# A change to a kernel

A Trainium2 kernel in Tile. Each change is traced through the code before it is run; then its result is given, and at the end why.

## The inputs

From the reference program:

~~~python
D_MODEL = 4096
BATCH = 1
SEQ = 256
DEPTH = 1
D_MIX = D_MODEL
D_POOL = D_MIX // 4
D_ATTN = D_MIX // 2
D_SSM = D_MIX - D_POOL - D_ATTN
POOL_WINDOWS = (2, 4, 8, 16)
N_POOL_GROUPS = len(POOL_WINDOWS)
POOL_GROUP = D_POOL // N_POOL_GROUPS
HEAD_DIM = 128
N_HEADS = D_ATTN // HEAD_DIM
Q_BLOCK = 128
SSM_GROUP = 16
N_SSM_GROUPS = D_SSM // SSM_GROUP
SSM_STATE = 64
D_IN = 2 * D_POOL + 4 * D_ATTN + 2 * D_SSM
EPS = 1e-6
kernel_name = "hybrid_pool_stickbreak_s5_parallel"
_SPLIT_SIZES = (D_POOL, D_POOL, D_ATTN, D_ATTN, D_ATTN, D_ATTN, D_SSM, D_SSM)
_SPLIT_OFFSETS = tuple(int(v) for v in np.cumsum(_SPLIT_SIZES)[:-1])
_drawn_inputs = setup_inputs
def setup_inputs(seed: int = 0) -> dict:
    key = jax.random.key(seed)
    ks = jax.random.split(key, 20)
    f32 = jnp.float32
    nrm = lambda k, shape, s: jax.random.normal(k, shape, f32) * s
    n_idx = jnp.arange(SSM_STATE, dtype=f32)
    return {
        "x": jax.random.normal(ks[0], (BATCH, SEQ, D_MODEL), f32),
        "ln_g": 1.0 + nrm(ks[1], (DEPTH, D_MODEL), 0.02),
        "w_in": nrm(ks[2], (DEPTH, D_MODEL, D_IN), D_MODEL ** -0.5),
        "w_pool": nrm(ks[3], (DEPTH, N_POOL_GROUPS, POOL_GROUP, POOL_GROUP), POOL_GROUP ** -0.5),
        "pool_scale": 1.0 + nrm(ks[4], (DEPTH, D_POOL), 0.1),
        "lam_re": -0.5 + nrm(ks[5], (DEPTH, N_SSM_GROUPS, SSM_STATE), 0.01),
        "lam_im": math.pi * n_idx + nrm(ks[6], (DEPTH, N_SSM_GROUPS, SSM_STATE), 0.01),
        "log_dt": jax.random.uniform(ks[7], (DEPTH, N_SSM_GROUPS), f32,
                                     math.log(1e-3), math.log(1e-1)),
        "b_re": nrm(ks[8], (DEPTH, N_SSM_GROUPS, SSM_STATE, SSM_GROUP), (2 * SSM_GROUP) ** -0.5),
        "b_im": nrm(ks[9], (DEPTH, N_SSM_GROUPS, SSM_STATE, SSM_GROUP), (2 * SSM_GROUP) ** -0.5),
        "c_re": nrm(ks[10], (DEPTH, N_SSM_GROUPS, SSM_GROUP, SSM_STATE), (2 * SSM_STATE) ** -0.5),
        "c_im": nrm(ks[11], (DEPTH, N_SSM_GROUPS, SSM_GROUP, SSM_STATE), (2 * SSM_STATE) ** -0.5),
        "d_skip": nrm(ks[12], (DEPTH, D_SSM), 1.0),
        "w_glu": nrm(ks[13], (DEPTH, D_SSM, 2 * D_SSM), D_SSM ** -0.5),
        "b_glu": nrm(ks[14], (DEPTH, 2 * D_SSM), 0.01),
        "branch_g": 1.0 + nrm(ks[15], (DEPTH, D_MIX), 0.02),
        "w_out": nrm(ks[16], (DEPTH, D_MIX, D_MODEL), (2 * DEPTH * D_MIX) ** -0.5),
        "final_g": 1.0 + nrm(ks[17], (D_MODEL,), 0.02),
    }
def setup_inputs(seed=0):
    import zlib
    import numpy as np
    out = dict(_drawn_inputs(seed))
    spreads = {}
    factors = {'ln_g': 4.689,
     'pool_scale': 2.977,
     'lam_re': 64.0,
     'lam_im': 41.112,
     'log_dt': 41.944,
     'b_re': 57.328,
     'b_im': 57.784,
     'c_re': 58.176,
     'c_im': 58.624,
     'b_glu': 29.004,
     'branch_g': 20.529,
     'final_g': 8.168}
    for name, (base, spread) in spreads.items():
        noise = np.random.default_rng([zlib.crc32(name.encode()), seed]).standard_normal(out[name].shape)
        drawn = base * np.exp(spread * noise) if base else spread * noise
        out[name] = __import__('jax').numpy.asarray(drawn.astype(out[name].dtype))
    for name, factor in factors.items():
        out[name] = (out[name] * factor).astype(out[name].dtype)
    return out
~~~

## The kernel

This version passes the check below. Parts that the changes do not touch are left out, as marked.

~~~python
import math
from collections import deque
from contextlib import ExitStack
import numpy as np
import concourse.bacc as bacc
import concourse.bass as bass
import concourse.tile as tile
from concourse import mybir
from concourse.bass_utils import run_bass_kernel_spmd
F32 = mybir.dt.float32
F32R = mybir.dt.float32r
BF16 = mybir.dt.bfloat16
I32 = mybir.dt.int32
AF = mybir.ActivationFunctionType
ALU = mybir.AluOpType
PSUM = bass.MemoryType.PSUM
P = 128
L = 256
D = 4096
KT = D // P
NU = 512
EPS = 1e-6
QS = 128.0 ** -0.5
WINDOWS = (2, 4, 8, 16)
G0 = 2.0 * math.sqrt(2.0 / math.pi)
MAGIC = 12582912.0
LOAD_AHEAD = 4
SPLIT_AHEAD = 2
HELD = 4
RING = 4
RING_OUT = 6
K4 = 6
T4 = 3
SEVEN = (4, 6, 7, 9, 11, 13)
WIDE = 2 * NU
WIDE_KINDS = ("w0", "w1", "w2", "w3")
WARM = 8
SQUARE_AT = (0, 1, 3, 4, 6, 7, 9, 10)
SSM_FROM = 30
SSM_RATE = 1.5
POOL_X, POOL_G, Q0, K0, V0, A_G, S_U, S_G = 0, 1024, 2048, 4096, 6144, 8192, 10240, 11264
IN_ORDER = (
    [("su", S_U + 512 * i) for i in range(2)]
    + [("px", POOL_X + 512 * i) for i in range(2)]
    + [("pg", POOL_G + 512 * i) for i in range(2)]
    + [("sg", S_G + 512 * i) for i in range(2)]
    + [("v", V0), ("q", Q0), ("k", K0)]
    + [("v", V0 + 512), ("q", Q0 + 512), ("k", K0 + 512)]
    + [("q", Q0 + 1024), ("k", K0 + 1024)]
)
LATE_AT = len(IN_ORDER) - 1
WIDE_IN = (
    (("v", V0 + 1024), ("v", V0 + 1536)),
    (("q", Q0 + 1536), ("k", K0 + 1536)),
    (("ag", A_G), ("ag", A_G + 512)),
    (("ag", A_G + 1024), ("ag", A_G + 1536)),
)
GLU_ORDER = (1024, 0, 1536, 512)
OUT_KT = list(range(0, 8)) + list(range(24, 32)) + list(range(8, 24))
OUT_FROM = 24 * 16 + 4 * 4
N_SUB = OUT_FROM + 8 * 16
def body(tc, a, out, ctx):
    nc = tc.nc
    V, S, T, G = nc.vector, nc.scalar, nc.tensor, nc.gpsimd
    ctx.enter_context(tc.manual_schedule(engines={mybir.EngineType.SP}))
    def side_dma(dst, src):
        d = S.dma_start(dst, src)
        tc.add_manual_dep(
            d.ins, state["gate"],
            mybir.DependencyInfo(mybir.DependencyClass.NoSync, mybir.DependencyReason.DATA),
            reason="after the first loads",
        )
    def pool(name, bufs=1, **kw):
        return ctx.enter_context(tc.tile_pool(name=name, bufs=bufs, **kw))
    cp = pool("const")
    xp = pool("xhl")
    wp = pool("stream")
    bp = pool("base")
    dp = pool("kept", space=bass.MemoryType.DRAM)
    psum_ctx = ExitStack()
    pm = psum_ctx.enter_context(tc.tile_pool(name="pmain", bufs=1, space=PSUM))
    pk = psum_ctx.enter_context(tc.tile_pool(name="pside", bufs=1, space=PSUM))
    mid_ctx, rx_ctx, wide_ctx = ExitStack(), ExitStack(), ExitStack()
    mp = mid_ctx.enter_context(tc.tile_pool(name="mid", bufs=1))
    def tt(o, x, y, op):
        V.tensor_tensor(o, x, y, op)
    def ts(o, x, s1, op0, s2=None, op1=None):
        if s2 is None:
            V.tensor_scalar(o, x, s1, None, op0)
        else:
            V.tensor_scalar(o, x, s1, s2, op0, op1)
    def stt(o, x, s, y, op0, op1):
        V.scalar_tensor_tensor(o, x, s, y, op0, op1)
    def act(o, x, f, **kw):
        return S.activation(o, x, f, **kw)
    ident = cp.tile([P, P], F32, name="ident")
    tneg = cp.tile([P, P], F32R, name="tneg")
    oneneg = cp.tile([P, P], F32R, name="oneneg")
    identb = cp.tile([P, P], BF16, name="identb")
    maskb = cp.tile([P, P], BF16, name="maskb")
    prm = cp.tile([P, 72], F32, name="prm")
    rtok = cp.tile([P, 2], F32, name="rtok")
    xt0 = mp.tile([P, 2, L], F32, tag="k4", bufs=K4, name="xt")
# ... lines 104 to 106 left out
    zeros = mp.tile([P, NU], BF16, tag="junk", bufs=1, name="zeros")
    V.memset(zeros, 0.0)
    idle = pk.tile([P, NU], F32, tag="ps", bufs=2, name="ps_i")
# ... lines 110 to 114 left out
    xhl = xp.tile([P, KT, 2, L], F32R, name="xhl")
    def rsqrt_mean(dst, ss, n, mean_over, tp, tag):
        m = tp.tile([P, n], F32, tag=tag, bufs=3, name="rs_m")
        t = tp.tile([P, n], F32, tag=tag, bufs=3, name="rs_t")
        ts(m, ss, 1.0 / mean_over, ALU.mult, EPS, ALU.add)
        act(t, m, AF.Ln)
        act(dst, t, AF.Exp, scale=-0.5)
        tt(t, dst, m, ALU.mult)
        stt(t, t, -0.5, dst, ALU.mult, ALU.mult)
        stt(dst, t, 1.5, dst, ALU.add, ALU.mult)
    wtiles, htiles = {}, {}
    def load_first():
        w = wp.tile([P, 2, NU], F32, tag="w", bufs=LOAD_AHEAD, name="w")
        nc.sync.dma_start(w[:, 0, :], a["ws"][0, :, 0, :])
        nc.sync.dma_start(xt0[:, 1, :], a["xT"][0, :, 1, :])
        nc.sync.dma_start(w[:, 1, :], a["ws"][0, :, 1, :])
        wtiles[0], xtiles[0] = w, xt0
    def load(i):
        ui, s, h = subs[i]
        kind, c, _ = units[ui]
        lent = i % (LOAD_AHEAD + 2) - LOAD_AHEAD
        if lent >= 0 and state["o"] is not None and kind == "out" and c < 3:
            w = state["o"][:, lent, 3 * WIDE:].rearrange("p (k n) -> p k n", k=2)
        elif lent >= 0 and state["lend"] and kind in ("w2", "w3"):
            w = mp.tile([P, 2, NU], F32, tag="u4", bufs=2, name="w")
        else:
            w = wp.tile([P, 2, NU], F32, tag="w", bufs=LOAD_AHEAD, name="w")
        nc.sync.dma_start(w, a["ws"][i])
        wtiles[i] = w
    def hi_lo(dst_hi, dst_lo, src):
        made = act(dst_hi, src, AF.Copy)
        tt(dst_lo, src, dst_hi.bitcast(F32), ALU.subtract)
        return made
    entries = [0]
    def ring():
        if state["rx"] is not None:
            n = entries[0]
            entries[0] += 1
            if n % RING_OUT >= RING:
                return [state["rx"].tile([P, WIDE], F32R, tag=k + "x", bufs=RING_OUT - RING, name=k) for k in ("hi", "lo")]
        return [wp.tile([P, WIDE], F32R, tag=k, bufs=RING, name=k) for k in ("hi", "lo")]
    def seven(i):
        ui, s, h = subs[i]
        return s in sevens_of(*units[ui][:2])
    def sevens_of(kind, c):
        return SEVEN[1:] if (kind, c) == ("out", 0) else SEVEN if kind == "out" or kind in WIDE_KINDS else ()
    def flat(w):
        return w.rearrange("p k n -> p (k n)")
    def split_seven(i):
        b, a = flat(wtiles.pop(i)), flat(wtiles.pop(i + 1))
        b11, b21, b12, b22 = b[:, 0:NU], b[:, NU:], a[:, 0:NU], a[:, NU:]
        t = [bp.tile([P, WIDE], F32, tag="t4", bufs=T4, name="t7") for _ in range(2)]
# ... lines 167 to 177 left out
    def split(i):
# ... lines 179 to 186 left out
        raw = ring()
        for n in (slice(0, NU), slice(NU, WIDE)) if i < 3 else (slice(0, WIDE),):
            made = hi_lo(raw[0][:, n], raw[1][:, n], w[:, n])
        if i == 12:
            state["gate"] = made.ins.name
        htiles[i] = raw
    def mm_seven(i, s, ps, pp, begin, end):
        raw, one, low, high = htiles.pop(i)
        left, right = slice(0, NU), slice(NU, WIDE)
        xa, xb, y = xhl[:, 2 * s], xhl[:, 2 * s + 1], state["s7"][s]
        lo_half, hi_half = slice(0, P), slice(P, L)
        for o, stat, pair, n, start, stop in (
            (pp[0], xa[:, :, lo_half], raw, left, begin, end),
            (ps[0][:, 0, :], xb[:, :, lo_half], raw, right, False, False),
            (ps[0][:, 1, :], y[:, 2], one, left, False, False),
            (pp[1], y[:, 0], low, left, begin, end),
            (pp[3], xa[:, :, hi_half], low, right, begin, end),
            (pp[2], y[:, 1], high, left, begin, end),
            (ps[1][:, 0, :], xb[:, :, hi_half], high, right, False, False),
        ):
            for k, (p, q) in enumerate(((0, 0), (0, 1), (1, 0))):
                T.matmul(o, stat[:, p, :], pair[q][:, n], start=start and k == 0, stop=stop and k == 2, skip_group_check=True)
    def join_seven(pp, o):
        e = [bp.tile([P, 2, NU], F32, tag="t4", bufs=T4, name="e7") for _ in range(2)]
        act(e[0][:, 0, :], pp[0], AF.Copy)
        tt(e[1][:, 0, :], e[0][:, 0, :], pp[2], ALU.add)
        tt(e[0][:, 1, :], e[1][:, 0, :], pp[1], ALU.add)
        tt(e[1][:, 0, :], e[1][:, 0, :], pp[3], ALU.add)
        tt(e[1][:, 1, :], e[1][:, 0, :], pp[1], ALU.add)
        if o is not None:
            for t in range(2):
                tt(o[:, t, :], o[:, t, :], e[t].rearrange("p h m -> p (h m)"), ALU.add)
        return e
    def row_sums(s, xa, xb):
        where = state["rows"]
        t = where.tile([P, 3, P], F32, tag="t", bufs=1, name="ts")
        tt(t[:, 0, :], xa[:, P:L], xb[:, P:L], ALU.add)
        tt(t[:, 1, :], t[:, 0, :], xa[:, 0:P], ALU.subtract)
        tt(t[:, 2, :], xb[:, 0:P], t[:, 1, :], ALU.subtract)
        y = where.tile([P, 3, 2, P], F32R, tag="y%d" % s, bufs=1, name="y7")
        hi_lo(y[:, :, 0, :], y[:, :, 1, :], t)
        state["s7"][s] = y
    def row_difference(xa):
        tt(xa[:, P:L], xa[:, 0:P], xa[:, P:L], ALU.subtract)
    def mm_tok(ps, stat, slots, pair, first, last, toks=(0, 1)):
        hi, lo = pair
        for t in toks:
            sl = slice(t * P, t * P + P)
            for kk, slot in enumerate(slots):
                n = slice(kk * NU, kk * NU + NU)
                begin, end = first and kk == 0, last and kk == 1
                T.matmul(ps[t], stat[:, slot, 0, sl], hi[:, n], start=begin, stop=False, skip_group_check=True)
                T.matmul(ps[t], stat[:, slot, 0, sl], lo[:, n], start=False, stop=False, skip_group_check=True)
                T.matmul(ps[t], stat[:, slot, 1, sl], hi[:, n], start=False, stop=end, skip_group_check=True)
    state = {"s7": {}, "rx": None, "po": None, "o": None, "held": False, "room": 0, "draining": False, "lend": False}
    xtiles = {}
    x_sums = cp.tile([P, 2, 8], F32, name="x_sums")
    def load_x(piece):
        xt = mp.tile([P, 2, L], F32, tag="k4", bufs=K4, name="xt")
        nc.sync.dma_start(xt, a["xT"][piece])
        xtiles[piece] = xt
    def split_x(kt):
        xt = xtiles[kt // 2][:, kt % 2, :]
        act(xhl[:, kt, 0, :], xt, AF.Copy, scale=ln_g[:, kt:kt + 1])
        stt(xhl[:, kt, 1, :], xt, ln_g[:, kt:kt + 1], xhl[:, kt, 0, :].bitcast(F32), ALU.mult, ALU.subtract)
    def load_again(s):
        xs = bp.tile([P, 2, L], F32, tag="t4", bufs=T4, name="xs")
        nc.sync.dma_start(xs, a["xT"][s])
        xtiles[s] = xs
    def sums_of_x(s):
        xs = xtiles.pop(s)
        for j in range(2):
            act(xs[:, j, :], xs[:, j, :], AF.Copy, scale=ln_g[:, 2 * s + j:2 * s + j + 1])
        row_sums(s, xs[:, 0, :], xs[:, 1, :])
        row_difference(xs[:, 0, :])
        hi_lo(xhl[:, 2 * s, 0, P:L], xhl[:, 2 * s, 1, P:L], xs[:, 0, P:L])
    def square_x(piece):
        xr = mp.tile([P, 2, NU], F32, tag="k4", bufs=K4, name="xsq")
        nc.sync.dma_start(xr, a["xr"][piece])
        square_sums(x_sums, xr, piece)
    def norm_x():
        s = cp.tile([P, 2], F32, name="s_x", tag="s_b", bufs=2)
        V.tensor_reduce(s, x_sums, mybir.AxisListType.X, ALU.add)
        rsqrt_mean(rtok, s, 2, D, cp, "rs")
    def log1pexp_parts(z, l):
        act(l, z, AF.Abs)
        act(l, l, AF.Exp, scale=-1.0)
        act(l, l, AF.Ln, bias=1.0)
    def sigmoid_of(z, s):
        log1pexp_parts(z, s)
        stt(s, z, 0.0, s, ALU.min, ALU.subtract)
        act(s, s, AF.Exp)
    def side_bank(name):
        if state["po"] is None:
            return pk.tile([P, 512], F32, tag="ps", bufs=2, name=name)
        state["turn"] = 1 - state["turn"]
        return wide_bank(state["side"] + state["turn"], name)[:, 0, :]
    def wide_bank(j, name):
        return state["po"].tile([P, 2, NU], F32, tag="b%d" % j, bufs=1, name=name)
    def transposed(y, emit):
        for h in range(2):
            ps = side_bank("ps_t")
            for c in range(2):
                for t in range(2):
                    T.transpose(ps[:, (c * 2 + t) * P:(c * 2 + t + 1) * P], y[:, t, (h * 2 + c) * P:(h * 2 + c + 1) * P], ident)
            for c in range(2):
                emit(h * 2 + c, ps[:, c * L:c * L + L])
            yield
    kept = [dp.tile([P, 4, L], F32, name="kept%d" % g) for g in range(6)]
    def keep(g):
        t = mp.tile([P, 4, L], F32, tag="k4", bufs=K4, name="yT")
        def emit(j, ps):
            kt = OUT_KT[4 * g + j]
            act(t[:, j, :], ps, AF.Copy, scale=branch_g[:, kt:kt + 1])
            if j == 3:
                G.dma_start(kept[g], t)
        return emit
    def place(g, t):
        for h in range(2):
            s = 2 * g + h
            if s in SEVEN[1:]:
                row_sums(s, t[:, 2 * h, :], t[:, 2 * h + 1, :])
                row_difference(t[:, 2 * h, :])
        hi_lo(xhl[:, 4 * g:4 * g + 4, 0, :], xhl[:, 4 * g:4 * g + 4, 1, :], t)
    def take_back(g):
        t = mp.tile([P, 4, L], F32, tag="k4", bufs=K4, name="yk")
        nc.sync.dma_start(t, kept[g])
        place(g, t)
    def put(g):
        t = mp.tile([P, 4, L], F32, tag="k4", bufs=K4, name="yT")
        def emit(j, ps):
            kt = OUT_KT[4 * g + j]
            act(t[:, j, :], ps, AF.Copy, scale=branch_g[:, kt:kt + 1])
            if j == 3:
                place(g, t)
        return emit
    def rows_again(s):
        t = bp.tile([P, 2, L], F32, tag="t4", bufs=T4, name="yk")
        G.dma_start(t, kept[s // 2][:, s % 2 * 2:s % 2 * 2 + 2, :])
        row_sums(s, t[:, 0, :], t[:, 1, :])
        row_difference(t[:, 0, :])
        hi_lo(xhl[:, 2 * s, 0, P:L], xhl[:, 2 * s, 1, P:L], t[:, 0, P:L])
    def square_sums(dst, y, n):
        junk = mp.tile([P, 512], BF16, tag="junk", bufs=1, name="junk")
        for t in range(2):
            act(junk, y[:, t, :], AF.Square, accum_out=dst[:, t, n:n + 1])
    def branch_norm(parts, width):
        r = cp.tile([P, 2], F32, name="r_b%d" % width, tag="r_b", bufs=3)
        s = cp.tile([P, 2], F32, name="s_b", tag="s_b", bufs=2)
        V.tensor_reduce(s, parts, mybir.AxisListType.X, ALU.add)
        rsqrt_mean(r, s, 2, width, cp, "rs")
        return r
    def gated(y, r, g1, g2=None):
        for t in range(2):
            stt(y[:, t, :], y[:, t, :], r[:, t:t + 1], g1[:, t, :], ALU.mult, ALU.mult)
        if g2 is not None:
            tt(y, y, g2, ALU.mult)
    pool_sums = cp.tile([P, 2, 2], F32, name="pool_sums")
    ypool = {}
    def pool_unit(u, px):
        yp = mp.tile([P, 2, NU], F32, tag="k4", bufs=K4, name="ypool")
        ypool[u] = yp
        for gg in range(2):
            g = 2 * u + gg
            band = ap.tile([P, 3 * P], F32, tag="band", bufs=1, name="band")
            side_dma(band, a["band"][g])
            wpl = ap.tile([P, 2, L], F32, tag="wpl", bufs=1, name="wpl")
            side_dma(wpl, a["wpl"][g])
            psc = ap.tile([P, L], F32, tag="psc", bufs=1, name="psc")
            side_dma(psc, a["psc"][g:g + 1, :].partition_broadcast(P))
            ps = pk.tile([P, 2, L], F32, tag="ps", bufs=2, name="ps_p")
            for c in range(2):
                cc = slice(gg * L + c * P, gg * L + c * P + P)
                T.matmul(ps[:, c, :], px[:, 0, cc], band[:, 0:L], start=c == 0, stop=False, skip_group_check=True)
                T.matmul(ps[:, c, P:L], px[:, 1, cc], band[:, L:L + P], start=False, stop=True, skip_group_check=True)
            yield
            pT = ap.tile([P, 2, L], F32, tag="pT", bufs=1, name="pT")
            act(pT, ps, AF.Copy)
            ps = pk.tile([P, 2, L], F32, tag="ps", bufs=2, name="ps_p2")
            for t in range(2):
                for c in range(2):
                    T.matmul(ps[:, t, :], pT[:, c, t * P:t * P + P], wpl[:, c, :], start=t == 0 and c == 0, stop=c == 1, skip_group_check=True)
            yield
            tt(yp[:, :, gg * L:gg * L + L], ps, psc.unsqueeze(1).broadcast_to([P, 2, L]), ALU.mult)
# ... lines 371 to 373 left out
    def pool_gate(u, z):
        sg = mp.tile([P, 2, NU], F32, tag="k4", bufs=K4, name="sgm")
        sigmoid_of(z, sg)
        yield
        if u == 0:
            state["r_pool"] = branch_norm(pool_sums, 1024)
        gated(ypool[u], state["r_pool"], z, sg)
        yield
        y = ypool.pop(u)
        yield from transposed(y, keep(u))
    u_parts = [mp.tile([P, 4, L], F32, tag="u4", bufs=2, name="uT") for n in range(2)]
    def uT(ct):
        return u_parts[ct // 4][:, ct % 4, :]
    glu, sgate = {}, {}
    def ssm_params(sp, k):
        raw = sp.tile([P, 3, 32], F32, name="raw")
        nc.sync.dma_start(raw, a["lam"])
        lre, lim, ldt = raw[:, 0, :], raw[:, 1, :], raw[:, 2, :]
        def tmp(n):
            return sp.tile([P, 32], F32, name=n, tag="sm_" + n)
# ... lines 394 to 398 left out
        e1 = sp.tile([P, 32], I32, name="e1")
        e2 = sp.tile([P, 32], I32, name="e2")
        def exact_exp(o, x):
            ts(r, x, 170.0, ALU.min, -170.0, ALU.max)
            ts(n1, r, 1.4426950408889634, ALU.mult, MAGIC, ALU.add)
            ts(n1, n1, MAGIC, ALU.subtract)
            stt(r, n1, -0.693359375, r, ALU.mult, ALU.add)
            stt(r, n1, 2.12194440054690583e-4, r, ALU.mult, ALU.add)
            ts(q, r, 1.0 / 5040.0, ALU.mult)
            for c in (1.0 / 720, 1.0 / 120, 1.0 / 24, 1.0 / 6, 0.5, 1.0):
                stt(q, q, c, r, ALU.add, ALU.mult)
            ts(q, q, 1.0, ALU.add)
            ts(n2, n1, 0.5, ALU.mult, MAGIC, ALU.add)
            ts(n2, n2, MAGIC, ALU.subtract)
            tt(n1, n1, n2, ALU.subtract)
            ts(e1, n1, 127.0, ALU.add, 8388608.0, ALU.mult)
            ts(e2, n2, 127.0, ALU.add, 8388608.0, ALU.mult)
            tt(q, q, e1.bitcast(F32), ALU.mult)
            tt(o, q, e2.bitcast(F32), ALU.mult)
# ... lines 418 to 425 left out
        tt(th, lim, dt, ALU.mult)
        ts(n1, th, 1.0 / math.pi, ALU.mult, MAGIC, ALU.add)
        ts(n1, n1, MAGIC, ALU.subtract)
        stt(r, n1, -3.140625, th, ALU.mult, ALU.add)
        stt(r, n1, -9.67502593994140625e-4, r, ALU.mult, ALU.add)
        stt(r, n1, -(math.pi - 3.140625 - 9.67502593994140625e-4), r, ALU.mult, ALU.add)
        ts(n2, n1, 0.5, ALU.mult, MAGIC, ALU.add)
        ts(n2, n2, MAGIC, ALU.subtract)
        stt(n1, n2, -2.0, n1, ALU.mult, ALU.add)
        tt(n1, n1, n1, ALU.mult)
        ts(n1, n1, -2.0, ALU.mult, 1.0, ALU.add)
        yield
        tt(w, r, r, ALU.mult)
        ts(q, w, 1.0 / math.factorial(13), ALU.mult)
        for c in (11, 9, 7, 5, 3):
            stt(q, q, (-1.0) ** ((c - 1) // 2) / math.factorial(c), w, ALU.add, ALU.mult)
        stt(q, q, 1.0, r, ALU.add, ALU.mult)
        e_re, e_im = k["pw"][:, 0, 0, :], k["pw"][:, 0, 1, :]
        tt(e_im, q, n1, ALU.mult)
        ts(q, w, -1.0 / math.factorial(14), ALU.mult)
        for c in (12, 10, 8, 6, 4, 2):
            stt(q, q, (-1.0) ** (c // 2) / math.factorial(c), w, ALU.add, ALU.mult)
        ts(q, q, 1.0, ALU.add)
        tt(e_re, q, n1, ALU.mult)
        yield
        f_re, f_im = k["f_re"], k["f_im"]
        tt(q, rho, e_re, ALU.mult)
        ts(q, q, 1.0, ALU.subtract)
        tt(w, rho, e_im, ALU.mult)
        tt(n1, lre, lre, ALU.mult)
# ... lines 456 to 480 left out
    def rotate(e, pw, m, ta, tb):
        n = e.shape[1]
        ta, tb = ta[:, :, :, 0:m], tb[:, :, :, 0:m]
        src = e[:, :, :, 0:m]
        tt(ta, src, pw[:, 0, :].unsqueeze(2).unsqueeze(3).broadcast_to([P, n, 2, m]), ALU.mult)
        tt(tb, src, pw[:, 1, :].unsqueeze(2).unsqueeze(3).broadcast_to([P, n, 2, m]), ALU.mult)
        tt(e[:, :, 0, m:2 * m], ta[:, :, 0, :], tb[:, :, 1, :], ALU.subtract)
        tt(e[:, :, 1, m:2 * m], ta[:, :, 1, :], tb[:, :, 0, :], ALU.add)
        yield
    def ssm(sp, wait_u):
        k = {
            "rho": sp.tile([P, 32], F32, name="rho"),
            "f_re": sp.tile([P, 32], F32, name="f_re"),
            "f_im": sp.tile([P, 32], F32, name="f_im"),
            "pw": sp.tile([P, 8, 2, 32], F32, name="pw"),
            "eb": sp.tile([P, 32, 2, 16], F32, name="eb"),
            "ta": sp.tile([P, 512], F32, name="ta"),
            "tb": sp.tile([P, 512], F32, name="tb"),
# ... lines 499 to 501 left out
        for ct in range(8):
# ... lines 503 to 505 left out
            cr = sp.tile([P, 4, 2, 32], F32, tag="cr", bufs=1, name="cr")
            side_dma(cr, a["cbd"][ct])
            cf = sp.tile([P, 4, 2, 32], F32, tag="cf", bufs=1, name="cf")
# ... lines 509 to 515 left out
            for half in range(2):
                et = sp.tile([P, 2, 2, L], F32, tag="et", name="et")
                g2 = slice(4 * ct + 2 * half, 4 * ct + 2 * half + 2)
                V.tensor_copy(et[:, :, :, 0:16], k["eb"][:, g2, :, :])
                for m in range(4, 8):
                    n = 1 << m
                    for j in range(2):
                        c, sn = (pw[:, m, x, 4 * ct + 2 * half + j:4 * ct + 2 * half + j + 1] for x in range(2))
                        tr = sp.tile([P, 2, P], F32, tag="zl"[j] + "g", bufs=1, name="tr")
# ... lines 525 to 528 left out
                u3 = sp.tile([96, 2, L], F32, tag="u3", bufs=1, name="u3")
# ... lines 530 to 533 left out
                b3 = sp.tile([96, 2, 2, P], F32, tag="b3", bufs=1, name="b3")
                side_dma(b3, a["bst"][2 * ct + half])
                u3r = sp.tile([96, 2, L], F32R, tag="u3r", bufs=1, name="u3r")
                b3r = sp.tile([96, 2, 2, P], F32R, tag="b3r", bufs=1, name="b3r")
# ... lines 538 to 542 left out
                for j in range(2):
                    pr = 4 * ct + 2 * half + j
                    ps = pk.tile([P, 2, L], F32, tag="ps", bufs=2, name="ps_bu")
# ... lines 546 to 553 left out
                    s = sp.tile([P, 2, L], F32, tag="s", bufs=4, name="s")
# ... lines 555 to 570 left out
            ps = pk.tile([P, 512], F32, tag="ps", bufs=2, name="ps_y")
# ... lines 572 to 575 left out
            y = sp.tile([P, L], F32, tag="yg", bufs=1, name="y")
            z = sp.tile([P, L], F32, tag="zg", bufs=1, name="z")
            l = sp.tile([P, L], F32, tag="lg", bufs=1, name="l")
            stt(y, uT(ct), d_skip[:, ct:ct + 1], ps[:, 0:L], ALU.mult, ALU.add)
            act(z, y, AF.Square)
            ts(z, z, 0.044715 * G0, ALU.mult, G0, ALU.add)
            tt(z, z, y, ALU.mult)
            sigmoid_of(z, l)
# ... lines 584 to 586 left out
    att_sums = cp.tile([P, 2, 4], F32, name="att_sums")
    def fetch(g, kinds):
        got = []
        for k in kinds:
            t = mp.tile([P, 4, L], F32, tag="k4", bufs=K4, name=k + "t")
            G.dma_start(t, far[k, g])
            got.append(t.rearrange("p (t c) m -> p t (c m)", t=2) if k == "v" else t)
        return got
    def attention(g, vt, qt, kt):
        ao = mp.tile([P, 2, NU], F32, tag="k4", bufs=K4, name="ao")
        for pair in range(2):
            while state["po"] is not None and state["room"] < 7 and not state["draining"]:
                yield
            if state["po"] is None:
                z = pk.tile([P, 4, L], F32, tag="pz", bufs=1, name="ps_z")
            else:
                z = wide_bank(state["side"], "ps_z").rearrange("p h (c m) -> p (h c) m", c=2)
            state["held"] = True
            z0, z1 = z[:, 0:2, :], z[:, 2, :].rearrange("p (c m) -> p c m", c=2)
            for j in range(2):
                h = 2 * pair + j
                T.matmul(z0[:, j, :], kt[:, h, 0:P], qt[:, h, :], start=j == 0, stop=False, skip_group_check=True)
                T.matmul(z1[:, j, :], kt[:, h, P:L], qt[:, h, P:L], start=j == 0, stop=False, skip_group_check=True)
            mb = maskb.unsqueeze(1).broadcast_to([P, 2, P])
            T.matmul(z0[:, :, 0:P], identb, mb, start=False, stop=False, skip_group_check=True)
            T.matmul(z1, identb, mb, start=False, stop=False, skip_group_check=True)
            yield
            zz = z[:, 0:3, :]
            l = apool.tile([P, 3, L], F32, tag="al", bufs=1, name="al")
            log1pexp_parts(zz, l)
            yield
            stt(l, zz, 0.0, l, ALU.max, ALU.add)
            hi = apool.tile([P, 3, L], F32R, tag="ah", bufs=1, name="ah")
            lo = apool.tile([P, 3, L], F32R, tag="ax", bufs=1, name="ax")
            act(hi, l, AF.Copy)
            tt(lo, l, hi.bitcast(F32), ALU.subtract)
            yield
            for part in (hi, lo):
                l1 = part[:, 2, :].rearrange("p (c m) -> p c m", c=2)
                T.matmul(z0, tneg, part[:, 0:2, :], start=False, stop=False, skip_group_check=True)
                T.matmul(z0[:, :, P:L], oneneg, l1, start=False, stop=part is lo, skip_group_check=True)
                T.matmul(z1, tneg, l1, start=False, stop=part is lo, skip_group_check=True)
            yield
            w = apool.tile([P, 3, L], F32, tag="al", bufs=1, name="aw")
            act(w, zz, AF.Exp)
            yield
            if state["po"] is None:
                po = pk.tile([P, 2, 2, P], F32, tag="ps", bufs=2, name="ps_av")
            else:
                po = wide_bank(state["side"] + 1, "ps_av")[:, 0, :].rearrange("p (t c m) -> p t c m", t=2, c=2)
            for j in range(2):
                hs = slice((2 * pair + j) * P, (2 * pair + j) * P + P)
                w1 = w[:, 2, j * P:j * P + P]
                T.matmul(po[:, 0, j, :], w[:, j, 0:P], vt[:, 0, hs], start=j == 0, stop=True, skip_group_check=True)
                T.matmul(po[:, 1, j, :], w[:, j, P:L], vt[:, 0, hs], start=False, stop=False, skip_group_check=True)
                T.matmul(po[:, 1, j, :], w1, vt[:, 1, hs], start=False, stop=True, skip_group_check=True)
            yield
            V.tensor_copy(ao[:, :, pair * L:pair * L + L], po.rearrange("p t c m -> p t (c m)"))
            state["held"] = False
            yield
        square_sums(att_sums, ao, g)
        aout[g] = dp.tile([P, 2, NU], F32, name="kept_a%d" % g)
        G.dma_start(aout[g], ao)
        yield
    def att_gate(u, z):
        sg = mp.tile([P, 2, NU], F32, tag="k4", bufs=K4, name="sgm")
        sigmoid_of(z, sg)
        tt(z, z, sg, ALU.mult)
        yield
        y = mp.tile([P, 2, NU], F32, tag="k4", bufs=K4, name="ya")
        G.dma_start(y, aout[u])
        if u == 0:
            state["r_att"] = branch_norm(att_sums, 2048)
        gated(y, state["r_att"], z)
        yield
        yield from transposed(y, (keep if u < 2 else put)(4 + u))
    cur = {}
    def times_r(z, src):
        for t in range(2):
            act(z[:, t, :], src[t], AF.Copy, scale=rtok[:, t:t + 1])
    def scaled(ps, name):
        z = mp.tile([P, 2, NU], F32, tag="k4", bufs=K4, name=name)
        times_r(z, ps)
        return z
    def scaled_wide(ps, e, h, name):
        z = scaled([ps[t][:, h, :] for t in range(2)], name)
        for t in range(2):
            stt(z[:, t, :], e[t][:, h, :], rtok[:, t:t + 1], z[:, t, :], ALU.mult, ALU.add)
        return z
    far = {}
    def away(kind, n, t):
        far[kind, n] = dp.tile([P, 4, L], F32, name="kept_%s%d" % (kind, n))
        G.dma_start(far[kind, n], t)
    def channels_away(kind, n, z):
        t = mp.tile([P, 4, L], F32, tag="k4", bufs=K4, name=kind + "t")
        yield from channels(z, t, QS if kind == "q" else 1.0)
        away(kind, n, t)
        yield
    def channels(z, dst, scale=1.0):
        for h in range(2):
            ps = side_bank("ps_c")
            for c in range(2):
                for t in range(2):
                    T.transpose(ps[:, (c * 2 + t) * P:(c * 2 + t + 1) * P], z[:, t, (h * 2 + c) * P:(h * 2 + c + 1) * P], ident)
            act(dst[:, 2 * h:2 * h + 2, :], ps.rearrange("p (c m) -> p c m", c=2), AF.Copy, scale=scale)
            yield
    def take_u(z, n):
        def gen():
            yield from channels(z, u_parts[n])
            u_done[0] = 4 * n + 4
        side_q.append(gen())
    ssm_q, side_q = deque(), deque()
    def pump(q, n):
        while q and n > 0:
            try:
                if next(q[0], "end") == "end":
                    q.popleft()
                    continue
            except StopIteration:
                q.popleft()
                continue
            n -= 1
    def drain(q):
        state["draining"] = True
        pump(q, 1 << 30)
        state["draining"] = False
    units = []
    for kind, c in IN_ORDER:
# ... lines 715 to 721 left out
    subs = []
    for ui, (kind, c, nk) in enumerate(units):
        for s in range(nk // 2):
            for h in range(2 if kind == "out" or kind in WIDE_KINDS else 1):
                subs.append((ui, s, h))
    assert len(subs) == N_SUB
# ... lines 728 to 732 left out
    ap = early_ctx.enter_context(tc.tile_pool(name="early", bufs=1))
    sp = ssm_ctx.enter_context(tc.tile_pool(name="ssm", bufs=1, side="right"))
    lp = None
    ep = None
    apool = None
    ssm_q.append(ssm(sp, lambda ct: ct < u_done[0]))
    glu_sums = cp.tile([P, 2, 2], F32, name="glu_sums")
    out_sums = cp.tile([P, 2, 4], F32, name="out_sums")
    def constants():
        nc.sync.dma_start(ident, a["cst"][0])
        for i, dst in ((1, tneg), (2, oneneg), (3, maskb)):
            raw = cp.tile([P, P], F32, name="raw", tag="rb", bufs=1)
            nc.sync.dma_start(raw, a["cst"][i])
            act(dst, raw, AF.Copy)
        V.tensor_copy(identb, ident)
    def start_att():
        nonlocal apool
        drain(side_q)
        early_ctx.close()
        apool = att_ctx.enter_context(tc.tile_pool(name="att", bufs=1, reuse_waits="tile"))
    def start_late():
        drain(ssm_q)
        ssm_ctx.close()
        state["rows"] = ctx.enter_context(tc.tile_pool(name="rows", bufs=1, side="right", reuse_waits="tile"))
    def start_wide():
        drain(side_q)
        psum_ctx.close()
        state["po"] = wide_ctx.enter_context(tc.tile_pool(name="pwide", bufs=1, space=PSUM, reuse_waits="tile"))
        state["turn"] = 0
    def start_rx():
        state["rx"] = rx_ctx.enter_context(tc.tile_pool(name="rx", bufs=1, side="right", reuse_waits="tile"))
        entries[0] = 0
    def start_glu():
        nonlocal lp
        rx_ctx.close()
        state["rx"] = None
        lp = late_ctx.enter_context(tc.tile_pool(name="late", bufs=1, side="right", reuse_waits="tile"))
    def start_end():
        nonlocal ep
        drain(side_q)
        att_ctx.close()
        mid_ctx.close()
        ep = end_ctx.enter_context(tc.tile_pool(name="end", bufs=1, side="right", reuse_waits="tile"))
        state["o"] = ep.tile([P, 2, D], F32, name="o")
    def start_bank(kind, c):
        first = {"w0": 2, "w1": 0, "w2": 0, "w3": 2}.get(kind, c % 2 * 2)
        state["side"] = 2 - first
        return [wide_bank(first + t, "pm") for t in range(2)]
    def products():
        p = [wide_bank(state["side"] + t, "p7") for t in range(2)]
        return [p[j // 2][:, j % 2, :] for j in range(4)]
    def load_rest(n):
        o = state["o"][:, :, n * WIDE:n * WIDE + WIDE]
        for h in range(2):
            G.dma_start(o[:, :, h * NU:h * NU + NU], a["xr"][2 * n + h])
        return o
    def load_fg(n):
        fg = ep.tile([P, WIDE], F32, tag="fg", bufs=1, name="fg")
        nc.sync.dma_start(fg.rearrange("p (h m) -> p h m", h=2), a["fg"][2 * n:2 * n + 2, :].partition_broadcast(P))
        return fg
    def finish(kind, c, n, ps):
        if kind == "su":
            if n == 0:
                state["ps0"] = ps
                return
            take_u(scaled(ps, "suz"), 1)
        elif kind == "px":
            side_q.append(pool_unit(n, scaled(ps, "px")))
        elif kind == "pg":
            side_q.append(pool_gate(n, scaled(ps, "pgz")))
        elif kind == "sg":
            z = scaled(ps, "sgz")
            sgate[n] = dp.tile([P, 2, NU], F32, name="kept_s%d" % n)
            def sgate_gen(z=z, n=n):
                sg = mp.tile([P, 2, NU], F32, tag="k4", bufs=K4, name="sgm")
                sigmoid_of(z, sg)
                yield
                tt(z, z, sg, ALU.mult)
                G.dma_start(sgate[n], z)
                yield
            side_q.append(sgate_gen())
        elif kind == "v":
            cur["v"] = scaled(ps, "vt")
        elif kind in ("q", "k"):
            if n == 2:
                side_q.append(channels_away(kind, n, scaled(ps, kind + "z")))
                return
            t = mp.tile([P, 4, L], F32, tag="k4", bufs=K4, name=kind + "t")
            side_q.append(channels(scaled(ps, kind + "z"), t, QS if kind == "q" else 1.0))
            cur[kind] = t
            if kind == "k":
                if apool is None:
                    start_att()
                side_q.append(attention(n, cur["v"], cur["q"], cur["k"]))
        elif kind == "glu":
            bias = lp.tile([P, NU], F32, tag="bias", bufs=1, name="bias")
            side_dma(bias, a["bgl"][n:n + 1, :].partition_broadcast(P))
            y = bp.tile([P, 2, NU], F32, tag="t4", bufs=T4, name="gl")
            for t in range(2):
                tt(y[:, t, :], ps[t], bias, ALU.add)
            if n % 2 == 0:
                def gate_gen(y=y):
                    sg = bp.tile([P, 2, NU], F32, tag="t4", bufs=T4, name="gs")
                    glu["sg"] = sg
                    sigmoid_of(y, sg)
                    yield
                side_q.append(gate_gen())
            else:
                def val_gen(y=y, n=n):
                    tt(y, y, glu.pop("sg"), ALU.mult)
                    yield
                    square_sums(glu_sums, y, n // 2)
                    yield
                    glu[n // 2] = y
                    if n == 3:
                        r = branch_norm(glu_sums, 1024)
                        for u in range(2):
                            yu, sg = glu.pop(u), sgs[u]
                            for t in range(2):
                                stt(sg[:, t, :], yu[:, t, :], r[:, t:t + 1], sg[:, t, :], ALU.mult, ALU.mult)
                            gates.append(transposed(sg, keep(2 + u)))
                        yield
                sgs = []
                if n == 3:
                    for u in range(2):
                        sgs.append(mp.tile([P, 2, NU], F32, tag="k4", bufs=K4, name="sgb"))
                        G.dma_start(sgs[u], sgate[u])
                side_q.append(val_gen())
        elif kind in WIDE_KINDS:
            e = state["joined"]
            parts = [(k, scaled_wide(ps, e, h, k + "z")) for h, (k, _) in enumerate(WIDE_IN[c])]
            for h, (k, z) in enumerate(parts):
                if k == "v":
                    away("v", 2 + h, z.rearrange("p t (c m) -> p (t c) m", m=L))
                elif k in ("q", "k"):
                    t = mp.tile([P, 4, L], F32, tag="u4", bufs=2, name=k + "t")
                    side_q.insert(h, channels(z, t, QS if k == "q" else 1.0))
                    cur[k] = t
                else:
                    gates.append(att_gate(2 * (c - 2) + h, z))
            if c == 0:
# ... lines 874 to 883 left out
    def split_glu():
        hhl = lp.tile([P, 8, 2, L], F32R, tag="h16", name="hhl")
        for n in range(2):
            hi_lo(hhl[:, 4 * n:4 * n + 4, 0, :], hhl[:, 4 * n:4 * n + 4, 1, :], u_parts[n])
        return hhl
    gates = []
    def gate_step(at, kind=None):
        if at in (-1, 0):
            for g in gates if kind != "w2" else ():
                next(g)
        elif at in (5, 7):
            for _ in gates[0]:
                pass
            gates.pop(0)
    loaded = split_to = 0
    hhl = None
    delayed = []
    for i, (ui, s, h) in enumerate(subs):
        kind, c, nk = units[ui]
        if ui == 1 and s == 0:
            constants()
        if ui == 1 and s in SQUARE_AT:
            square_x(SQUARE_AT.index(s))
        if ui == 1 and s == 12:
            with tc.high_priority():
                norm_x()
                take_u(scaled(state.pop("ps0"), "suz"), 0)
        wide = kind == "out" or kind in WIDE_KINDS
        at = 2 * s + h
        if s == 0 and h == 0:
            if ui == LATE_AT:
                start_late()
            if kind == "w0":
                start_wide()
                start_rx()
            if kind == "glu" and c == 0:
                start_glu()
                hhl = split_glu()
            if kind == "w2":
                drain(side_q)
                late_ctx.close()
# ... lines 925 to 928 left out
            elif kind == "glu":
                state["side"] = 0
                pair = wide_bank(2 + c % 2, "pm")
                ps = [pair[:, t, :] for t in range(2)]
            else:
                ps = [pm.tile([P, NU], F32, tag="c%d" % t, bufs=2, name="pm") for t in range(2)]
        if kind == "out" and (c > 0 and at == 0 or c == 0 and at == 14):
            if c == 0:
                start_end()
            state["o_n"] = load_rest(c)
        while loaded < min(len(subs), i + 1 + LOAD_AHEAD + (2 if state["o"] is not None or kind in ("w2", "w3") else 0)):
            if loaded == 0:
                load_first()
            else:
                if loaded < KT // 2:
                    load_x(loaded)
                load(loaded)
            loaded += 1
        while split_to < min(len(subs), i + 1 + SPLIT_AHEAD):
            split(split_to)
            split_to += 1
        if ui == LATE_AT:
            if s in SEVEN:
                load_again(s)
            if s - 1 in SEVEN:
                sums_of_x(s - 1)
        if kind == "w3" and s in (2, 4, 6, 8, 10, 12) and h == 0:
            take_back(s // 2 - 1)
        rows = hhl if kind == "glu" else xhl
        if seven(i):
            if h == 0:
                if s == sevens_of(kind, c)[0]:
                    assert not state["held"]
                    pp = products()
                mm_seven(i, s, ps, pp, s == sevens_of(kind, c)[0], s == SEVEN[-1])
                if s == SEVEN[-1]:
                    if kind == "out":
                        state["fg"] = load_fg(c)
                    state["joined"] = join_seven(pp, state["o_n"] if kind == "out" else None)
        else:
            pair = htiles.pop(i)
            late = i >= N_SUB - HELD
            into = [ps[t][:, h, :] for t in range(2)] if wide else ps
            mm_tok(into, rows, (2 * s, 2 * s + 1), pair, s == 0, s == nk // 2 - 1, (0,) if late else (0, 1))
            if late:
                delayed.append((s, h, pair))
        if s == nk // 2 - 1 and h == (1 if wide else 0):
            n = nth.get(kind, 0)
            nth[kind] = n + 1
            if (kind, n) != ("out", 3):
                finish(kind, c if kind in WIDE_KINDS else n, n, ps)
            if gates and wide:
                gate_step(-1)
        if kind == "out" and c == 0 and at == 11:
            rows_again(SEVEN[0])
        if not wide and (kind != "glu" or c < 3 or s < 2):
            state["room"] = 7
            pump(side_q, 3)
            if kind == "glu" and (c, s) == (3, 1):
                state["room"] = 0
                while state["held"]:
                    pump(side_q, 1)
        elif wide and gates and at < 31:
            gate_step(at, kind)
        elif wide and 1 <= at < 2 * SEVEN[0]:
            state["room"] = 2 * SEVEN[0] - at
            pump(side_q, 1)
            if at == 2 * SEVEN[0] - 1:
                state["room"] = 0
                while state["held"]:
                    pump(side_q, 1)
        if i >= SSM_FROM:
            want = (i - SSM_FROM) * SSM_RATE
            while ssm_steps[0] < want and ssm_q:
                pump(ssm_q, 1)
                ssm_steps[0] += 1
    o, last, fg = state["o"], state["o_n"], state["fg"]
    sums = cp.tile([P, 2, 2], F32, name="last_sums")
    for t in range(2):
        for h in range(2):
            cols = slice(h * NU, h * NU + NU)
            if t == 1:
                for s, h1, pair in delayed:
                    if h1 == h:
                        mm_tok([None, ps[1][:, h, :]], xhl, (2 * s, 2 * s + 1), pair, False, s == KT // 2 - 1, (1,))
            tt(last[:, t, cols], ps[t][:, h, :], last[:, t, cols], ALU.add)
            act(state["joined"][t][:, h, :], last[:, t, cols], AF.Square, accum_out=sums[:, t, h:h + 1])
        tt(out_sums[:, t, 3:4], sums[:, t, 0:1], sums[:, t, 1:2], ALU.add)
        r = cp.tile([P, 1], F32, name="r_out%d" % t)
        ss = cp.tile([P, 1], F32, name="ss_out%d" % t)
        V.tensor_reduce(ss, out_sums[:, t, :], mybir.AxisListType.X, ALU.add)
        rsqrt_mean(r, ss, 1, D, cp, "rs")
        rows = slice(t * P, t * P + P)
        for at, wide, eng in ((0, 512, V), (512, 512, S), (1024, 1024, V), (2048, 1024, S), (3072, 1024, V)):
            cs = slice(at, at + wide)
            if eng is S:
                act(o[:, t, cs], o[:, t, cs], AF.Copy, scale=r)
            elif at == 3072:
                stt(o[:, t, cs], o[:, t, cs], r, fg, ALU.mult, ALU.mult)
            else:
                ts(o[:, t, cs], o[:, t, cs], r, ALU.mult)
            nc.sync.dma_start(out[rows, cs], o[:, t, cs])
    end_ctx.close()
    rx_ctx.close()
    wide_ctx.close()
def layout(x, ln_g, w_in, w_pool, pool_scale, lam_re, lam_im, log_dt, b_re, b_im, c_re, c_im,
# ... lines 1035 to 1038 left out
    ws = np.empty((N_SUB, P, 2, NU), f)
    at = 0
    def put(w, cols, order):
        nonlocal at
        n = len(order) // 2
        v = w.reshape(-1, P, w.shape[1])[order, :, cols:cols + NU]
        ws[at:at + n] = v.reshape(n, 2, P, NU).transpose(0, 2, 1, 3)
        at += n
    def put_wide(w, order, blocks):
        nonlocal at
        rows = w.reshape(-1, P, w.shape[1])[order]
        for s in range(len(order) // 2):
            for b in blocks:
                ws[at] = rows[2 * s:2 * s + 2, :, b:b + NU].transpose(1, 0, 2)
                at += 1
    for kind, c in IN_ORDER:
        put(w_in, c, list(range(KT)))
# ... lines 1056 to 1060 left out
    for n in range(4):
        put_wide(w_out, OUT_KT, [n * WIDE, n * WIDE + NU])
    assert at == N_SUB
    i = np.arange(P)
    cst = np.zeros((4, P, P), f)
    cst[0] = np.eye(P, dtype=f)
    cst[1] = np.where(i[:, None] >= i[None, :], -1.0, 0.0)
    cst[2] = -1.0
    cst[3] = np.where(i[:, None] >= i[None, :], -1e38, 0.0)
    t = np.arange(L)
    band = np.zeros((4, P, 3 * P), f)
    for g, w in enumerate(WINDOWS):
        inside = (t[:, None] <= t[None, :]) & (t[:, None] > t[None, :] - w)
        m = np.where(inside, 1.0 / np.minimum(t + 1, w)[None, :], 0.0) - np.eye(L)
        band[g, :, 0:L] = m[0:P]
        band[g, :, L:] = m[P:, P:]
    prm = np.concatenate([
        np.asarray(ln_g)[0].reshape(32, P).T, np.asarray(branch_g)[0].reshape(32, P).T,
        np.asarray(d_skip)[0].reshape(8, P).T], axis=1).astype(f)
    def rows(v):
        return np.asarray(v).reshape(32, 2 * 64).T
    lam = np.stack([rows(np.asarray(lam_re)[0]), rows(np.asarray(lam_im)[0]),
                    rows(np.repeat(np.asarray(log_dt)[0][:, None], 64, axis=1))], axis=1).astype(f)
    bst = np.zeros((16, 3, 2, 16, 2, 2, 2, 64), f)
    cbd = np.zeros((8, 2, 64, 4, 2, 2, 16), f)
# ... lines 1086 to 1107 left out
def build(nc, arrays):
    a = {k: nc.dram_tensor("in_" + k, v.shape, mybir.dt.from_np(v.dtype), kind="ExternalInput").ap() for k, v in arrays.items()}
    out = nc.dram_tensor("out", (L, D), F32, kind="ExternalOutput").ap()
    with tile.TileContext(nc, schedule_with_timeline_sim=True) as tc:
        with ExitStack() as ctx:
            body(tc, a, out, ctx)
def kernel(**inputs):
    arrays = layout(**inputs)
    nc = bacc.Bacc("TRN2", target_bir_lowering=False, num_devices=1)
    build(nc, arrays)
    r = run_bass_kernel_spmd(nc, [{"in_" + k: v for k, v in arrays.items()}], core_ids=[0])
    return np.asarray(r.results[0]["out"]).reshape(1, L, D)
~~~

## The check

Each version is built for the chip and then run in the instruction-level simulator with its race detector on. The run must end, and the outputs must be finite and agree with the reference within bounds. A version can fail by a data race, a semaphore race, a deadlock, NaN or inf, wrong values, a read of memory that it has not written, or a refusal by the build. The simulator fills memory that was never written with NaN and refuses most reads of bytes that still belong to an earlier tile. Tile gives a tile its slot at its first write; tiles of one tag take their slots in the order in which the code first writes them, while other ready work may be reordered; a deadlock over slots is found when the kernel is built. The race detector takes semaphore waits and drains, with what follows from them, as order. Queue order serves between TensorE's matmuls and transposes, except in the row-tile case below; on another engine it does not order a compute instruction's write after an earlier compute instruction's read, whatever the distance. It also counts as data races, when nothing orders them, two engines on one PSUM bank and 32-partition quadrant, reads included; two matmuls from different row tiles of one tiling mode into one bank and quadrant; and two Pool instructions in which different Q7 cores both read or both write the same 16 partitions, the cores being counted from each operand's start partition. A wait on an engine's compute instruction covers its earlier compute instructions. Most reads of SBUF or PSUM bytes last written under another tensor's name are refused, padding included.

## Change 1, to the kernel above

~~~diff
--- before.py
+++ after.py
@@ -31,7 +31,7 @@
 RING_OUT = 6
 K4 = 6
 T4 = 3
-SEVEN = (4, 6, 7, 9, 11, 13)
+SEVEN = (4, 6, 7, 9, 10, 12, 13)
 WIDE = 2 * NU
 WIDE_KINDS = ("w0", "w1", "w2", "w3")
 WARM = 8
@@ -219,7 +219,7 @@
         return e
     def row_sums(s, xa, xb):
         where = state["rows"]
-        t = where.tile([P, 3, P], F32, tag="t", bufs=1, name="ts")
+        t = bp.tile([P, 3, P], F32, tag="t4", bufs=T4, name="ts")
         tt(t[:, 0, :], xa[:, P:L], xb[:, P:L], ALU.add)
         tt(t[:, 1, :], t[:, 0, :], xa[:, 0:P], ALU.subtract)
         tt(t[:, 2, :], xb[:, 0:P], t[:, 1, :], ALU.subtract)
@@ -775,7 +775,7 @@
         ep = end_ctx.enter_context(tc.tile_pool(name="end", bufs=1, side="right", reuse_waits="tile"))
         state["o"] = ep.tile([P, 2, D], F32, name="o")
     def start_bank(kind, c):
-        first = {"w0": 2, "w1": 0, "w2": 0, "w3": 2}.get(kind, c % 2 * 2)
+        first = {"w0": 2, "w1": 0, "w2": 2, "w3": 0}.get(kind, 2 - c % 2 * 2)
         state["side"] = 2 - first
         return [wide_bank(first + t, "pm") for t in range(2)]
     def products():
@@ -825,7 +825,7 @@
                     start_att()
                 side_q.append(attention(n, cur["v"], cur["q"], cur["k"]))
         elif kind == "glu":
-            bias = lp.tile([P, NU], F32, tag="bias", bufs=1, name="bias")
+            bias = mp.tile([P, NU], F32, tag="k4", bufs=K4, name="bias")
             side_dma(bias, a["bgl"][n:n + 1, :].partition_broadcast(P))
             y = bp.tile([P, 2, NU], F32, tag="t4", bufs=T4, name="gl")
             for t in range(2):
@@ -968,10 +968,15 @@
         else:
             pair = htiles.pop(i)
             late = i >= N_SUB - HELD
+            border = kind == "w2" and at < 2
             into = [ps[t][:, h, :] for t in range(2)] if wide else ps
-            mm_tok(into, rows, (2 * s, 2 * s + 1), pair, s == 0, s == nk // 2 - 1, (0,) if late else (0, 1))
-            if late:
+            mm_tok(into, rows, (2 * s, 2 * s + 1), pair, s == 0, s == nk // 2 - 1, (0,) if late or border else (0, 1))
+            if late or border:
                 delayed.append((s, h, pair))
+            if border and at == 1:
+                for s1, h1, pair in delayed:
+                    mm_tok([None, ps[1][:, h1, :]], rows, (2 * s1, 2 * s1 + 1), pair, s1 == 0, False, (1,))
+                delayed.clear()
         if s == nk // 2 - 1 and h == (1 if wide else 0):
             n = nth.get(kind, 0)
             nth[kind] = n + 1
~~~

### Trace

1. The diff, in order.
 - `SEVEN` goes from 6 to 7 entries: 11 leaves, 10 and 12 enter. This touches the `y%d` tags, `state["s7"]`, and the `t4` and ring tags.
 - `t` in `row_sums` moves from pool `rows` to `bp`, tag `t4` (3 slots).
 - `start_bank`: w2 now starts at 2, w3 at 0, out at `2 - c % 2 * 2`. This touches PSUM tags b0..b3.
 - `bias` moves from `lp` to `mp`, tag `k4` (6 slots).
 - `border`: in w2 at `at` 0 and 1 only token half 0 is multiplied. Half 1 follows at `at` 1 through `delayed`.

2. Space, in bytes per partition.
 - xhl is 65536. The stream pool is 16384 + 32768 = 49152. base is 12288. mid is 24576 + 1024 + 8192 = 33792. const is about 3400 with padding. att is 3 × 3072 = 9216. Together these are about 173384.
 - `rows` was 1536 + 6 × 3072 = 19968 and becomes 7 × 3072 = 21504.
 - With rx (2 × 2 × 4096 = 16384) the new total is 211272.
 - With late, the old total was 173384 + 19968 + 18432 = 211784. The new one is 173384 + 21504 + 16384 = 211272.
 - The limit is about 212992. The new peak lies below the old peak, so the const estimate cancels. The end phase, without mid and att, is smaller. Space holds.

3. Does every new `SEVEN` index have sums of x before w0?
 - In unit `LATE_AT`, `if s in SEVEN: load_again(s)` and `if s - 1 in SEVEN: sums_of_x(s - 1)` cover 4, 6, 7, 9, 10, 12 and 13, the last at s = 14.
 - `sums_of_x(s-1)` rewrites `xhl[:, 2(s-1), :, P:L]` after that unit's products of s-1 were written. The dependency on xhl orders it, and w0 starts afterwards.

4. Does `t4` with three slots hold in that unit?
 - At s = 7: xs6, xs7, then t for 6, three live. After that xs6 and t are free, and at s = 8 there are xs7 and t.
 - At s = 10: xs9, xs10, t. At s = 13: xs12, xs13, t. So the peak is three.
 - Could the SP queue block on xs10? Its slot comes from tiles whose last readers belong to `sums_of_x(7)`, written at s = 8. Their inputs were loaded earlier on SP, so no cycle arises.

5. `t4` in the wide units: do the new `t` tiles meet `split_seven` (two t7) or `join_seven` (two e)?
 - In w3, `take_back` at s = 8, 10, 12 runs `row_sums` for 6 and 7, for 9, and for 10. The e pair appears only at s = 13 and is last read in `finish` after s = 15. No `row_sums` lies between.
 - At out 0, `put` for group 6 at `at` 5 makes t for 12 and 13, after the e of w3 is done.
 - At `at` 11, `rows_again(4)` holds yk and t. The t7 pair of s = 6 was written before it and depends only on weights, ring slots and earlier products. No cycle shows.

6. Are y10 and y12 rewritten at the right time for out?
 - y10: w3 reads it at `at` 20, and `take_back(5)` rewrites it at `at` 24. xhl slots 20..23 belong to s = 10 and 11, which w3 has also read by then.
 - y12 and y13: `place(6, t)` runs from `put(6)` at out 0 `at` 5, after w3. Out 0 first needs them at s = 12.
 - `place` tests `SEVEN[1:]`, so s = 11 now keeps plain rows and takes the plain path in `seven(i)`. Both sides agree.

7. Ring entries for consecutive indices. `split` writes s+1 before `mm_seven(s)` is written, so more entries may be asked for than six. The waiting engines are those that split, while TensorE needs only the finished split of s to free the slots. Pairs 9,10 and 12,13 therefore wait on TensorE and TensorE does not wait on them. The inner lines of `split_seven` are left out and not judged.

8. PSUM banks. Each `wide_bank` is [P, 2, 512] fp32, two banks; four tags fill eight.
 - glu: `side` 0, pair b2 or b3, so c = 3 sits in b3.
 - w2: first 2, so ps = b2, b3; products and side banks use b0, b1.
 - w3: ps b0, b1, side b2, b3. out 0: ps b2, b3. out 1: b0, b1. out 2: b2, b3. out 3: b0, b1.
 - Each unit's ps is the previous unit's side pair. Products in that pair were read by `join_seven` at s = 13, and side transposes come at `at` 5 and 7, before products at s = 4 (`at` 8) or s = 6. The `drain(side_q)` before w2 runs with side 0, clear of b2 and b3.
 - Tags have one slot, so each new tile waits for the earlier one's readers.

9. The border.
 - w2 writes b2 first, while VectorE may still read glu 3 in b3: different banks, so no conflict.
 - At `at` 1, `delayed` holds (0,0,pair) and (0,1,pair). The loop writes `ps[1][:, 0, :]` and `ps[1][:, 1, :]`, each with `s1 == 0` and so `start` on its first matmul. The Trainium skill's PSUM page says such a flag clears the written bits of one bank; the two h lie in separate banks, so neither harms the other.
 - At s = 1 half 1 accumulates with `first` False, after the border in TensorE order.
 - `pair` is shadowed only after use, `s` and `h` are not. `rows` is xhl. `delayed.clear()` leaves the list empty for `late`. Each of the two w2 entries is used exactly once per half.
 - Ring entries stay a little longer: at `at` 1 the entries 0..3 are live, which fits four slots.

10. `bias` in `k4`: can it deadlock?
 - At the first glu finish, nine pumps have gone by: four to the two `channels` generators, the rest to attention 2. Live: vt, qt, kt, ao of attention 2, possibly vt of 3, and bias, at most six.
 - At glu 3: two sgs and bias, three.
 - The bias is read at once by `tt(y[:, t, :], ps[t], bias, ALU.add)`, one PSUM and one SBUF input, all 512 columns written by the DMA. The lines in `finish` that queue attention 2 and 3 are left out, so the count has a small open part.

11. Operands of the moved `t`: all three columns are written by `tt` before `hi_lo` reads them, under one name. Nothing unwritten is read.

12. Weighing. No step ends in a failure. The riskiest new access is w2's write of b3 after glu 3, closed by the one-slot tag `"b%d"` and the delayed half with its own `start`. Next is `t4` with three slots, closed by the count of three in step 4. The left-out attention lines around `k4` keep some doubt about a deadlock. The forecast is a pass.

Verdict before the run: it passes the check (chance of passing: 82 in 100).

### Result

The version passed the check.

## Why change 1 passed

A near version deadlocked:

~~~text
DeadlockException: Deadlock detected!
Tile hi_9061 (needed by I-9063, InstActivation from kernel.py::95) is waiting for a slot of tag 'hi' (without tag= or offset=, a tile's tag is its name) of pool 'stream' (bufs=4); all of that tag's slots are held by hi_8949, hi_8967, hi_9025, hi_9037.
Tile pm_9018 (needed by I-9047, InstMatmult from kernel.py::238) is waiting for a slot of tag 'b3' of pool 'pwide' (bufs=1); all of that tag's slots are held by pm_8910.
Tile gl_8985 (needed by I-8986, InstTensorTensor from kernel.py::86) is waiting for a slot of tag 't4' of pool 'base' (bufs=3); all of that tag's slots are held by bias_8983, gl_8787, gs_8904.
[cut]
~~~

From that version to this one:

~~~diff
--- before.py
+++ after.py
@@ -826,5 +826,5 @@
                 side_q.append(attention(n, cur["v"], cur["q"], cur["k"]))
         elif kind == "glu":
-            bias = bp.tile([P, NU], F32, tag="t4", bufs=T4, name="bias")
+            bias = mp.tile([P, NU], F32, tag="k4", bufs=K4, name="bias")
             side_dma(bias, a["bgl"][n:n + 1, :].partition_broadcast(P))
             y = bp.tile([P, 2, NU], F32, tag="t4", bufs=T4, name="gl")
~~~

The place most likely to break is `t4` (three slots) at the fourth glu result. By then `val_gen` has stored the n = 1 product with `glu[n // 2] = y`, which stays until `if n == 3:` reads it. The n = 2 gate `gs` stays until `tt(y, y, glu.pop("sg"), ALU.mult)` at n = 3. The new `gl` takes the third slot, so three tiles fill three slots.

The line that keeps it right is `bias = mp.tile([P, NU], F32, tag="k4", bufs=K4, name="bias")`. In the near version `bias` also came from `t4` and was written first, by its DMA. The message shows that state: `gl_8985` waits while `bias_8983`, `gl_8787` and `gs_8904` hold every slot. The bias is released only after `tt(y[:, t, :], ps[t], bias, ALU.add)`, which must write `gl_8985`; the other two are released only by work that needs that same tile.

`pm_9018` on `b3` is likely a consequence: `pm_8910`, likely glu 3's pair, is read by that same `tt`. The `hi` wait likely follows from the products held up.

The deciding rule, that a tile waits until a slot of its tag is released, comes from the message. The lifetimes come from the code. The original kernel kept `bias` in `lp`, under its own tag.

On a chip. No chip run of this version is shown, and a pass in the simulator leaves that open.

The trace in hindsight. The forecast was right, but no step made the deciding count. Step 10 looked at `k4` alone; `t4` at glu 3 (old `gl`, `gs`, new `gl`: three of three) was never counted. Step 12 says `t4` is "closed by the count of three in step 4", but step 4 counts only the `LATE_AT` unit, so that closure does not cover glu.

Step 8 is false in "Each unit's ps is the previous unit's side pair": w2 takes b2 and b3, while glu's side is 0, so its side pair is b0 and b1. Step 9 treats that border separately.

The pass settles the doubt about `k4` in step 10, which rested on left-out lines of `finish`, and the ring doubt in step 7, for the build and the simulator.

To carry over. When a short-lived tile moves to a tag with few slots, count that tag at every stage that uses it, including tiles kept for a later unit, and check that the tile's last reader does not itself need a new slot of the same tag.
